# Moving the three-part bf16 cutting of the modulation weights from the last branch to the MLP's modulation round, with new pace, batch and homes

A Trainium2 kernel in Tile, reviewed for correctness before it was run.

## The reference

~~~python
import jax, jax.numpy as jnp
from jax import lax
import numpy as np
D_MODEL = 2048
BATCH = 1
SEQ = 256
DEPTH = 1
DEC_BATCH = 8
DEC_SEQ = 1
PAST_LEN = 2048
PAGE_SIZE = 128
N_BRANCH = 3
BRANCH_WIDTH = D_MODEL // 2
SGU_GROUPS = 8
SGU_CHUNK = 128
SGU_GROUP_WIDTH = BRANCH_WIDTH // SGU_GROUPS
HG_HEADS = 8
HG_DK = BRANCH_WIDTH // HG_HEADS
HG_DV = BRANCH_WIDTH // HG_HEADS
GLA_HEADS = 4
GLA_DK_TOTAL = BRANCH_WIDTH // 2
GLA_DK = GLA_DK_TOTAL // GLA_HEADS
GLA_DV = BRANCH_WIDTH // GLA_HEADS
GLA_RANK = 16
GLA_TAU = 16.0
D_FF = 4 * D_MODEL
REC_CHUNK = 64
EPS = 1e-6
IN_SPLITS = (2 * BRANCH_WIDTH, BRANCH_WIDTH, BRANCH_WIDTH, BRANCH_WIDTH, BRANCH_WIDTH, GLA_DK_TOTAL, GLA_DK_TOTAL, BRANCH_WIDTH, BRANCH_WIDTH, GLA_RANK, N_BRANCH * D_MODEL)
IN_WIDTH = sum(IN_SPLITS)
kernel_name = 'hybrid_sgu_hgrn2_gla_decoder_step'
def rmsnorm(x, g):
    xf = x.astype(jnp.float32)
    y = xf * lax.rsqrt(jnp.mean(xf * xf, axis=-1, keepdims=True) + EPS)
    return (y * g.astype(jnp.float32)).astype(x.dtype)
def layernorm(x, g, b):
    xf = x.astype(jnp.float32)
    mu = jnp.mean(xf, axis=-1, keepdims=True)
    xc = xf - mu
    y = xc * lax.rsqrt(jnp.mean(xc * xc, axis=-1, keepdims=True) + EPS)
    return (y * g.astype(jnp.float32) + b.astype(jnp.float32)).astype(x.dtype)
def head_rmsnorm(o, g):
    y = o * lax.rsqrt(jnp.mean(o * o, axis=-1, keepdims=True) + EPS)
    return y * g.astype(jnp.float32)
def gated_linear_recurrence(q, k, v, log_f, s0):
    B, T, H, _ = q.shape
    dv = v.shape[-1]
    C = min(REC_CHUNK, T)
    n = -(-T // C)
    pad = n * C - T
    def prep(a):
        a = jnp.pad(a.astype(jnp.float32), ((0, 0), (0, pad), (0, 0), (0, 0)))
        return a.reshape(B, n, C, H, a.shape[-1]).transpose(1, 0, 2, 3, 4)
    qs, ks, vs, ls = prep(q), prep(k), prep(v), prep(log_f)
    causal = jnp.tril(jnp.ones((C, C), dtype=bool))[None, :, :, None, None]
    def step(S, inp):
        qc, kc, vc, lc = inp
        b = jnp.cumsum(lc, axis=1)
        diff = b[:, :, None] - b[:, None, :]
        decay = jnp.exp(jnp.where(causal, diff, -jnp.inf))
        att = jnp.einsum('bthd,bshd,btshd->bhts', qc, kc, decay)
        o = jnp.einsum('bhts,bshv->bthv', att, vc) + jnp.einsum('bthd,bhdv->bthv', qc * jnp.exp(b), S)
        b_last = b[:, -1]
        S = jnp.exp(b_last)[..., None] * S + jnp.einsum('bshd,bshv->bhdv', kc * jnp.exp(b_last[:, None] - b), vc)
        return S, o
    S, os_ = lax.scan(step, s0.astype(jnp.float32), (qs, ks, vs, ls))
    o = os_.transpose(1, 0, 2, 3, 4).reshape(B, n * C, H, dv)[:, :T]
    return o, S
def spatial_gating(u, v, w_s, b_s):
    B, T, G, e = v.shape
    n = -(-T // SGU_CHUNK)
    pad = n * SGU_CHUNK - T
    vp = jnp.pad(v, ((0, 0), (0, pad), (0, 0), (0, 0))).reshape(B, n, SGU_CHUNK, G, e)
    mask = jnp.tril(jnp.ones((SGU_CHUNK, SGU_CHUNK), dtype=v.dtype))
    s = jnp.einsum('gnm,bcmge->bcnge', w_s * mask, vp) + b_s.T[:, :, None]
    s = s.reshape(B, n * SGU_CHUNK, G, e)[:, :T]
    return u * s
def hgrn_lower_bounds(hg_lb):
    p = jax.nn.softmax(hg_lb.astype(jnp.float32), axis=0)
    return jnp.maximum(jnp.cumsum(p, axis=0) - p[0:1], 0.0)
def trunk(x, c, s_hg, s_gla, p):
    B, T, _ = x.shape
    lb_all = hgrn_lower_bounds(p['hg_lb'])
    hg_states, gla_states, v_rows = [], [], []
    offsets = [int(o) for o in np.cumsum(IN_SPLITS)[:-1]]
    for l in range(DEPTH):
        mod = jax.nn.silu(c) @ p['w_ada'][l] + p['b_ada'][l]
        sh1, sc1, gt1, sh2, sc2, gt2 = jnp.split(mod[:, None, :], 6, axis=-1)
        h = rmsnorm(x, p['g_pre_mix'][l]) * (1.0 + sc1) + sh1
        z = h @ p['w_in'][l]
        (z_uv, hq, hf, hi, hg, gq, gk, gv, gr, glr, z_gate) = jnp.split(z, offsets, axis=-1)
        uv = jax.nn.gelu(z_uv)
        u, v = jnp.split(uv, 2, axis=-1)
        v = layernorm(v, p['sgu_ln_g'][l], p['sgu_ln_b'][l])
        v_rows.append(v)
        y_a = spatial_gating(u.reshape(B, T, SGU_GROUPS, SGU_GROUP_WIDTH), v.reshape(B, T, SGU_GROUPS, SGU_GROUP_WIDTH), p['sgu_w_s'][l], p['sgu_b_s'][l]).reshape(B, T, BRANCH_WIDTH)
        lb = lb_all[l].reshape(HG_HEADS, HG_DK)
        zf = hf.astype(jnp.float32).reshape(B, T, HG_HEADS, HG_DK)
        log_f = jnp.logaddexp(jnp.log(lb), jnp.log1p(-lb) + jax.nn.log_sigmoid(zf))
        k_hg = (1.0 - lb) * jax.nn.sigmoid(-zf)
        q_hg = jax.nn.silu(hq.astype(jnp.float32)).reshape(B, T, HG_HEADS, HG_DK)
        o_hg, S_hg = gated_linear_recurrence(q_hg, k_hg, hi.reshape(B, T, HG_HEADS, HG_DV), log_f, s_hg[l])
        y_b = (head_rmsnorm(o_hg, p['hg_norm_g'][l]).reshape(B, T, BRANCH_WIDTH) * jax.nn.silu(hg.astype(jnp.float32))).astype(x.dtype)
        log_a = jax.nn.log_sigmoid((glr @ p['gla_w_up'][l] + p['gla_b_up'][l]).astype(jnp.float32)) / GLA_TAU
        q_g = gq.reshape(B, T, GLA_HEADS, GLA_DK)
        k_g = gk.reshape(B, T, GLA_HEADS, GLA_DK).astype(jnp.float32) * (GLA_DK ** -0.5)
        o_g, S_g = gated_linear_recurrence(q_g, k_g, gv.reshape(B, T, GLA_HEADS, GLA_DV), log_a.reshape(B, T, GLA_HEADS, GLA_DK), s_gla[l])
        y_c = (head_rmsnorm(o_g, p['gla_norm_g'][l]).reshape(B, T, BRANCH_WIDTH) * jax.nn.silu(gr.astype(jnp.float32))).astype(x.dtype)
        gates = jax.nn.sigmoid(z_gate).reshape(B, T, N_BRANCH, D_MODEL)
        branches = (y_a, y_b, y_c)
        merged = gates[:, :, 0] * (branches[0] @ p['w_branch'][l, 0])
        for n_b in range(1, N_BRANCH):
            merged = merged + gates[:, :, n_b] * (branches[n_b] @ p['w_branch'][l, n_b])
        out = merged @ p['w_out'][l]
        x = x + gt1 * rmsnorm(out, p['g_post_mix'][l])
        h2 = rmsnorm(x, p['g_pre_mlp'][l]) * (1.0 + sc2) + sh2
        y2 = jnp.square(jax.nn.relu(h2 @ p['w_mlp_up'][l])) @ p['w_mlp_down'][l]
        x = x + gt2 * rmsnorm(y2, p['g_post_mlp'][l])
        hg_states.append(S_hg)
        gla_states.append(S_g)
    return x, jnp.stack(hg_states), jnp.stack(gla_states), jnp.stack(v_rows)
def setup_inputs(seed: int = 0) -> dict:
    key = jax.random.key(seed)
    ks = jax.random.split(key, 32)
    def nrm(k, shape, scale):
        return jax.random.normal(k, shape, jnp.float32) * scale
    def gain(k, shape):
        return 1.0 + 0.1 * jax.random.normal(k, shape, jnp.float32)
    return {
        'x_prompt': nrm(ks[0], (BATCH, SEQ, D_MODEL), 1.0),
        'x_sample': nrm(ks[1], (DEC_BATCH, DEC_SEQ, D_MODEL), 1.0),
        'state_hgrn': nrm(ks[2], (DEPTH, DEC_BATCH, HG_HEADS, HG_DK, HG_DV), 0.5),
        'state_gla': nrm(ks[3], (DEPTH, DEC_BATCH, GLA_HEADS, GLA_DK, GLA_DV), 0.5),
        'c_prompt': nrm(ks[4], (BATCH, D_MODEL), 1.0),
        'c_sample': nrm(ks[5], (DEC_BATCH, D_MODEL), 1.0),
        'w_ada': nrm(ks[6], (DEPTH, D_MODEL, 6 * D_MODEL), 0.5 * D_MODEL ** -0.5),
        'b_ada': nrm(ks[7], (DEPTH, 6 * D_MODEL), 0.01),
        'g_pre_mix': gain(ks[8], (DEPTH, D_MODEL)),
        'g_post_mix': gain(ks[9], (DEPTH, D_MODEL)),
        'g_pre_mlp': gain(ks[10], (DEPTH, D_MODEL)),
        'g_post_mlp': gain(ks[11], (DEPTH, D_MODEL)),
        'w_in': nrm(ks[12], (DEPTH, D_MODEL, IN_WIDTH), D_MODEL ** -0.5),
        'sgu_ln_g': gain(ks[13], (DEPTH, BRANCH_WIDTH)),
        'sgu_ln_b': nrm(ks[14], (DEPTH, BRANCH_WIDTH), 0.01),
        'sgu_w_s': nrm(ks[15], (DEPTH, SGU_GROUPS, SGU_CHUNK, SGU_CHUNK), SGU_CHUNK ** -0.5),
        'sgu_b_s': gain(ks[16], (DEPTH, SGU_GROUPS, SGU_CHUNK)),
        'hg_lb': nrm(ks[17], (DEPTH, BRANCH_WIDTH), 1.0),
        'hg_norm_g': gain(ks[18], (DEPTH, HG_DV)),
        'gla_w_up': nrm(ks[19], (DEPTH, GLA_RANK, GLA_DK_TOTAL), GLA_RANK ** -0.5),
        'gla_b_up': nrm(ks[20], (DEPTH, GLA_DK_TOTAL), 0.1),
        'gla_norm_g': gain(ks[21], (DEPTH, GLA_DV)),
        'w_branch': nrm(ks[22], (DEPTH, N_BRANCH, BRANCH_WIDTH, D_MODEL), BRANCH_WIDTH ** -0.5),
        'w_out': nrm(ks[23], (DEPTH, D_MODEL, D_MODEL), D_MODEL ** -0.5),
        'w_mlp_up': nrm(ks[24], (DEPTH, D_MODEL, D_FF), D_MODEL ** -0.5),
        'w_mlp_down': nrm(ks[25], (DEPTH, D_FF, D_MODEL), D_FF ** -0.5),
    }
def reference(x_prompt, x_sample, state_hgrn, state_gla, c_prompt, c_sample, w_ada, b_ada, g_pre_mix, g_post_mix, g_pre_mlp, g_post_mlp, w_in, sgu_ln_g, sgu_ln_b, sgu_w_s, sgu_b_s, hg_lb, hg_norm_g, gla_w_up, gla_b_up, gla_norm_g, w_branch, w_out, w_mlp_up, w_mlp_down):
    params = {
        'w_ada': w_ada, 'b_ada': b_ada,
        'g_pre_mix': g_pre_mix, 'g_post_mix': g_post_mix,
        'g_pre_mlp': g_pre_mlp, 'g_post_mlp': g_post_mlp,
        'w_in': w_in, 'sgu_ln_g': sgu_ln_g, 'sgu_ln_b': sgu_ln_b,
        'sgu_w_s': sgu_w_s, 'sgu_b_s': sgu_b_s,
        'hg_lb': hg_lb, 'hg_norm_g': hg_norm_g,
        'gla_w_up': gla_w_up, 'gla_b_up': gla_b_up, 'gla_norm_g': gla_norm_g,
        'w_branch': w_branch, 'w_out': w_out,
        'w_mlp_up': w_mlp_up, 'w_mlp_down': w_mlp_down,
    }
    zero_hg = jnp.zeros((DEPTH, BATCH, HG_HEADS, HG_DK, HG_DV), jnp.float32)
    zero_gla = jnp.zeros((DEPTH, BATCH, GLA_HEADS, GLA_DK, GLA_DV), jnp.float32)
    y_prompt, hgrn_prompt, gla_prompt, _ = trunk(x_prompt, c_prompt, zero_hg, zero_gla, params)
    y_sample, hgrn_sample, gla_sample, sgu_v_sample = trunk(x_sample, c_sample, state_hgrn, state_gla, params)
    return (y_prompt, y_sample, hgrn_prompt, gla_prompt, hgrn_sample, gla_sample, sgu_v_sample)
_drawn_inputs = setup_inputs
def setup_inputs(seed=0):
    import zlib
    import numpy as np
    out = dict(_drawn_inputs(seed))
    spreads = {}
    factors = {'sgu_ln_b': 5.788, 'sgu_b_s': 2.796, 'hg_norm_g': 3.735, 'gla_norm_g': 3.447}
    for name, (base, spread) in spreads.items():
        noise = np.random.default_rng([zlib.crc32(name.encode()), seed]).standard_normal(out[name].shape)
        drawn = base * np.exp(spread * noise) if base else spread * noise
        out[name] = __import__('jax').numpy.asarray(drawn.astype(out[name].dtype))
    for name, factor in factors.items():
        out[name] = (out[name] * factor).astype(out[name].dtype)
    return out
~~~

## The kernel before

This version passed the check below.

Parts that the change does not touch are left out, as marked.

~~~python
from contextlib import ExitStack
import concourse.bass as bass
import concourse.tile as tile
from concourse import mybir
from concourse._compat import with_exitstack
F32 = mybir.dt.float32
F32R = mybir.dt.float32r
I32 = mybir.dt.int32
BF16 = mybir.dt.bfloat16
AF = mybir.ActivationFunctionType
ALU = mybir.AluOpType
PSUM = bass.MemoryType.PSUM
DRAM = bass.MemoryType.DRAM
P = 128
D = 2048
KT = D // P
NP = 256
NS = 8
NT = NP + NS
NC = 1 + NS
BW = 1024
FF = 8192
EPS = 1e-6
GLA_TAU = 16.0
RANK = 16
GLA_SCALE = 128.0 ** -0.5
LEVELS = (16, 8, 4, 2, 1)
KC = 4
CW = 256
RAW_BUFS = 4
ADA_RAW = 2
SPLIT_BUFS = 6
NBLK = 28
CHUNKS = (2, 2, 4, 4, 4)
RATES = ((1.8, 0.5), (1.6, 0.5), (1.25, 0.5), (1.0, 0.5))
ST_BUFS = 4
VB_BUFS = 2
N_PRE = 6
PRE_AT = (2, 3, 4)
ADA_BATCH = 4
ADA_LEAD = 3
PAIRED = 72
LOAD_AHEAD = 5
SPLIT_AHEAD = 2
N_BRANCH = 3
READY = object()
SLOT_WAIT = 4
HELD_OWED = 1.0
LEVELS_HELD = 3
FETCHED = 4
UPDATE_RATE = 9.0
AGE = 2
ADA_LAND = 4
# ... lines 54 to 62 left out
):
    nc = tc.nc
    V, S, T = nc.vector, nc.scalar, nc.tensor
    cp = ctx.enter_context(tc.tile_pool(name="cp", bufs=1))
    blkp = ctx.enter_context(tc.tile_pool(name="blkp", bufs=NBLK))
    rawp = ctx.enter_context(tc.tile_pool(name="rawp", bufs=RAW_BUFS))
    splp = ctx.enter_context(tc.tile_pool(name="splp", bufs=SPLIT_BUFS))
    tp = ctx.enter_context(tc.tile_pool(name="tp", bufs=2))
    dp = ctx.enter_context(tc.tile_pool(name="dp", bufs=1, space=DRAM))
    pmm = ctx.enter_context(tc.tile_pool(name="pmm", bufs=2, space=PSUM))
    psm = ctx.enter_context(tc.tile_pool(name="psm", bufs=3, space=PSUM))
    pada = ctx.enter_context(tc.tile_pool(name="pada", bufs=1, space=PSUM))
# ... lines 75 to 78 left out
    def blk(shape=None, dt=F32):
        shape = shape or [P, 4, NT]
        return blkp.tile(shape, dt, tag="b", name=nm("b"))
    def sm(shape=None):
        return psm.tile(shape or [P, 512], F32, tag="sm", name=nm("sm"))
    def tmp(shape, tag, bufs=2):
        return tp.tile(shape, F32, tag=tag, name=nm(tag), bufs=bufs)
    def const(shape, name, dt=F32):
        return cp.tile(shape, dt, tag=name, name=name)
# ... lines 88 to 247 left out
    class Rounds:
        def __init__(self):
            self.todo, self.ws, self.done, self.at = [], [], None, 0
            self.pace, self.batch = 5, 1
            self.thirds, self.cuts, self.cut_at, self.over, self.homes = False, [], 0, 0, []
        def load(self, place=None):
            r, k = self.todo.pop(0)
            ws = []
            for i in range(2):
                if place or self.ws:
                    w = blk([P, 1024])
                else:
                    w = rawp.tile([P, 1024], F32, tag="araw", name=nm("araw"), bufs=ADA_RAW)
# ... lines 261 to 263 left out
            parts = []
            if self.thirds:
                self.cuts.append((now[0], self.cut(ws, parts)))
            else:
# ... lines 268 to 270 left out
        def home(self):
            h = self.homes.pop(0) if self.homes else "b"
            self.homes += [h] if h != "b" or self.homes else []
            if h == "att":
                return att.rearrange("p h d -> p (h d)").bitcast(BF16).rearrange("p (i n) -> p i n", i=2)
            if h == "b":
                return blk([P, 2, 1024], BF16)
            return [tp.tile([P, 1024], BF16, tag=h, name=nm(h), bufs=ST_BUFS if h == "st" else VB_BUFS) for _ in range(2)]
# ... lines 279 to 300 left out
        def goal(self):
            return self.batch + (self.extra if any(len(x[3]) == 1 for x in self.ws) else 0)
        def may_load(self):
            if not self.todo:
                return False
            if not self.thirds:
                return not self.full()
            return len(self.ws) < self.goal() or len(self.ws) == self.goal() and len(self.cuts) <= self.over
        def full(self):
            if not self.ws:
                return False
            left = sum(1 for t in self.todo if t[0] == self.ws[0][0])
            if not self.thirds:
                return len(self.ws) >= self.batch or left == 0
            return self.ready() >= self.goal() or left == 0 and not self.cuts
        def due(self):
# ... lines 317 to 322 left out
        def tick(self):
            if self.cuts and now[0] >= self.cuts[0][0] + ADA_LAND:
                self.cut_next()
            if self.may_load() and now[0] >= self.at + self.pace:
                self.load()
        def steps(self, n=None):
            done, self.done = self.done, None
            n = self.ready() if n is None else n
            for r, k, _, parts in self.ws[:n]:
                if k == 0:
                    self.acc = pada.tile([P, 512], F32, tag="ada", name=nm("ada"))
# ... lines 334 to 341 left out
            if done:
# ... lines 343 to 350 left out
                )
                if self.thirds:
                    for p in range(1, 3):
                        add(out, out, rows[:, :, :, p * NC:(p + 1) * NC])
        def drain(self):
            while self.todo or self.ws or self.done:
# ... lines 357 to 360 left out
                else:
                    self.steps()
    rounds = Rounds()
    now = [0]
    class Queue:
# ... lines 366 to 426 left out
    class First:
# ... lines 428 to 439 left out
        def steps(self, b):
            if b == 0:
                self.acc = pada.tile([P, 512], F32, tag="ada", name=nm("ada"))
# ... lines 443 to 445 left out
        def wide(self, b, end):
            if b == 0:
                self.acc = pada.tile([P, 512], F32, tag="ada", name=nm("ada"))
# ... lines 449 to 513 left out
    FB = 1024
    NFB = FF // FB
# ... lines 516 to 548 left out
    class Stream:
        def __init__(self, items):
            self.items, self.raw, self.parts, self.at = items, {}, {}, 0
        def load(self, i):
            w, k, n, c0, width = self.items[i]
            if i < PAIRED and n == 4:
# ... lines 555 to 557 left out
                for h in range(2):
                    if spare:
                        t = rawp.tile([P, 2, 2 * width], F32, tag="araw", name=nm("araw"), bufs=ADA_RAW)
                    else:
                        t = rawp.tile([P, 2, 2 * width], F32, tag="raw", name=nm("raw"))
# ... lines 563 to 567 left out
            t = rawp.tile([P, n, width], F32, tag="raw", name=nm("raw"))
# ... lines 569 to 572 left out
        def split(self, i):
            n, width = self.items[i][2], self.items[i][4]
            h = n // 2
            for raw in self.raw.pop(i):
                hi = splp.tile([P, h, width], F32R, tag="whi", name=nm("whi"))
# ... lines 578 to 582 left out
                lo = splp.tile([P, h, width], F32R, tag="wlo", name=nm("wlo"))
# ... lines 584 to 632 left out
    def slot():
# ... lines 634 to 656 left out
        if sv:
# ... lines 658 to 660 left out
            for h in range(4):
                for i, (_, _, b, sts) in enumerate(sv):
                    T.matmul(po[32 * h:32 * h + 32, :], qm[:, h, b, :], sts[h // nh][:, h % nh, :], start=i == 0, stop=i == len(sv) - 1)
        if rounds.due():
            rounds.steps()
        for pl, x in zip(pls, lv):
            x[4](pl)
# ... lines 668 to 670 left out
    def background():
# ... lines 672 to 679 left out
        if wait and any(x[1][0].i == 2 for x in samples):
            wait += 2
        if rounds.due() and (wait or now[0] >= rounds.at + rounds.pace) or wait >= SLOT_WAIT:
            slot()
        rounds.tick()
    def new_acc():
        return pmm.tile([P, 2, 512], F32, tag="mm", name=nm("mm"))
# ... lines 687 to 710 left out
    for i in range(2):
        for base, dst, fn in ((2048, HQ, AF.Silu), (3072, HF, None), (4096, HI, None)):
            for g in range(2):
                begin.append((base + 512 * i + g * CW, dst, i, g, fn))
    rounds.todo += [(r, k) for r in (2, 3, 4) for k in range(KT)]
    rounds.batch = 2
    consts_a = []
    def const_a(src):
# ... lines 719 to 790 left out
    for raw in stream[0].raw.pop(0):
        hi = splp.tile([P, 1, 512], F32R, tag="whi", name=nm("whi"))
        lo = splp.tile([P, 1, 512], F32R, tag="wlo", name=nm("wlo"))
# ... lines 794 to 844 left out
    for ci, n in enumerate(CHUNKS):
        final = ci == len(CHUNKS) - 1
        gn = 4 // n
        for gi in range(len(begin) // gn):
# ... lines 849 to 873 left out
            if final:
                if gi % 8 == 0:
                    rounds.steps()
                if gi % 4 == 0:
                    rounds.load()
                if gi % 3 == 0 and srcs_a:
                    const_a(srcs_a.pop(0))
# ... lines 881 to 909 left out
    def mixer_a():
# ... lines 911 to 927 left out
        for v in vtk:
            st = tmp([P, 2, 6], "bst", 1)
            for i in range(2):
                V.bn_stats(st[:, i, :], v[:, i * 512:(i + 1) * 512])
            ag = tmp([P, 2], "bag", 1)
            V.bn_aggr(ag, st)
            rs = tmp([P, 1], "lnr", 1)
            rstd_small(ag[:, 1:2], 1.0, rs)
# ... lines 936 to 1000 left out
    def log_sigmoid(out, z, a):
# ... lines 1002 to 1008 left out
        yield
    att = const([P, 8, P], "att")
    nc.gpsimd.memset(att, 0.0)
    kept = const([P, 3, 2, 4 * NS], "kept")
    vs_d = dp.tile([3, 8 * NS, P], F32, tag="vs_d", name="vs_d")
    class Group:
        pass
    def hg_group(i):
        G = Group()
# ... lines 1018 to 1049 left out
    def gla_group():
        G = Group()
# ... lines 1052 to 1081 left out
    def samples_r(G):
# ... lines 1083 to 1091 left out
        def fetch(b, h):
            odd = fetched[0] % 3 == 2
            fetched[0] += 1
            st = tmp([P, nh, dv], "vbc" if odd else "st", VB_BUFS if odd else ST_BUFS)
            nc.gpsimd.dma_start(st, G.s_in(b, h, nh))
            ahead.append((st, now[0]))
        for s in steps[0:2]:
            fetch(*s)
# ... lines 1100 to 1145 left out
    def mixer_r(G):
        dv = G.dv
        nj, nh = dv // P, 512 // dv
        W = 4 * dv
# ... lines 1150 to 1193 left out
        for m in (32, 64):
# ... lines 1195 to 1209 left out
            def put(ps, m=m):
                if m == 32:
                    S.copy(att[0:32, :, 32:64], ps[0:32])
                    S.copy(att[64:96, :, 96:128], ps[64:96])
                else:
                    S.copy(att[0:64, :, 64:128], ps[0:64])
            levels.append((now[0], e, e, m, put))
        cv = v4(c, P)
# ... lines 1218 to 1237 left out
        for b in range(4):
            r = slice(32 * b, 32 * b + 32)
            S.copy(att[r, :, r], a32[r])
        yield
        kt = blk([P, 2, 512])
# ... lines 1243 to 1267 left out
        for hf in range(2):
            for h0 in range(0, 4, nh):
                ps = sm([P, nh, dv])
                for i in range(nh):
                    h = h0 + i
                    if hf == 0:
                        T.matmul(ps[:, i, :], att[:, 2 * h, :], vr(0, h), start=True, stop=True)
                    else:
                        T.matmul(ps[:, i, :], attx[:, h, :], vr(0, h), start=True, stop=False)
                        T.matmul(ps[:, i, :], att[:, 2 * h + 1, :], vr(1, h), start=False, stop=True)
                yield
                S.copy(ot[h0 // nh][:, hf, :].rearrange("p (h v) -> p h v", h=nh), ps)
# ... lines 1280 to 1302 left out
    def states():
        todo = [(G, b, h) for G in Gs for b in range(NS) for h in range(0, 4, 512 // G.dv)]
        ahead, done = [], []
        def fetch(G, b, h):
            nj, nh = G.dv // P, 512 // G.dv
            st, v = tmp([P, nh, G.dv], "st", ST_BUFS), tmp([P, 4, P], "vbc", VB_BUFS)
            nc.gpsimd.dma_start(st, G.s_in(b, h, nh))
            r0 = 4 * nj * b + h * nj
            nc.gpsimd.dma_start(v, vs_d[G.i, r0:r0 + 4, :].partition_broadcast(P))
            ahead.append((st, v.rearrange("p (h j) v -> p h (j v)", h=nh)))
        def token():
            nc.gpsimd.tensor_copy(tmp([P, 16], "sa")[:, 0:1], paced[0])
# ... lines 1315 to 1321 left out
        for n, (G, b, h) in enumerate(todo):
            nh = 512 // G.dv
            st, v = ahead.pop(0)
            for half in range(2):
                yield lambda: paced[0] is not None
                token()
                hs = range(half * nh // 2, (half + 1) * nh // 2)
                fk = tmp([P, 16], "sx")[:, 0:nh].rearrange("p (c i) -> p c i", c=2)
                nc.gpsimd.tensor_copy(fk, kept[:, G.i].rearrange("p c (h b) -> p c h b", h=4)[:, :, h + hs[0]:h + hs[-1] + 1, b])
                write()
                for j, i in enumerate(hs):
                    S.activation(st[:, i, :], st[:, i, :], AF.Copy, scale=fk[:, 0, j:j + 1])
                    V.scalar_tensor_tensor(st[:, i, :], v[:, i, :], fk[:, 1, j:j + 1], st[:, i, :], ALU.mult, ALU.add)
                if half == 0 and n + 1 < len(todo):
                    fetch(*todo[n + 1])
            done.append((G.s_out(b, h, nh), st))
        yield lambda: paced[0] is not None
        token()
        write()
    def finish(*which):
        ends = []
        for i in which:
            bg.drain(gens[i])
            G = Gs[i]
            while not hasattr(G, "os"):
                bs.drain(bs.g[0])
            ends += [(G.os[:, j * P:(j + 1) * P], G.o[j]) for j in range(G.dv // P)]
        ps = sm([P, len(ends), 4, 32])
        for j, (rows, _) in enumerate(ends):
            T.transpose(ps[:, j].rearrange("p h c -> p (h c)"), rows, ident)
        for j, (_, o) in enumerate(ends):
            V.tensor_copy(o[:, :, NP:NT], ps[:, j, :, 0:NS])
    gens, Gs = [], []
    for i in range(2):
        Gs.append(hg_group(i))
        gens.append(mixer_r(Gs[i]))
        bg.g.append(gens[i])
    rate[:] = RATES[0]
    Gs.append(gla_group())
    gens.append(mixer_r(Gs[2]))
    bg.g.append(gens[2])
    mg = [None] * 4
    mh, ml = [], []
    def yparts(ys):
        h, l = [], []
        for y in ys:
            a, b = blk(dt=F32R), blk(dt=F32R)
            split(y, a, b)
            h.append(a)
            l.append(b)
            bg.owed -= 0.8
        return tiles(h), tiles(l)
    def branch(n, parts):
        for m in range(8):
            if m == 0:
                yh, yl = parts()
            z = zin(9232 + n * D + m * CW)
            gt = tmp([P, 2, NT], "gt")
            S.activation(gt, z, AF.Tanh, scale=0.5)
            pr = linear(w_branch[0, n], 0, 8, m * CW, CW, yh, yl)
            if n == 0 and m % 2 == 0:
                mg[m // 2] = blk()
            dst = pair(mg[m // 2], m % 2)
            if n == 0:
                V.scalar_tensor_tensor(dst, gt, 1.0, pr, ALU.add, ALU.mult)
            else:
                V.scalar_tensor_tensor(gt, gt, 1.0, pr, ALU.add, ALU.mult)
                add(dst, dst, gt)
            if n == 2 and m % 2 == 1:
                a, b = blk(dt=F32R), blk(dt=F32R)
                S.activation(a, mg[m // 2], AF.Copy, scale=0.5)
                V.scalar_tensor_tensor(b, mg[m // 2], 0.5, a.bitcast(F32), ALU.mult, ALU.subtract)
                mh.append(a)
                ml.append(b)
    def gate_tiles(c0):
        out = [blk(), blk()]
        for s in range(4):
            z = zin(c0 + s * CW)
            gt = pair(out[s // 2], s % 2)
            S.activation(gt, z, AF.Tanh, scale=0.5)
            V.scalar_tensor_tensor(gt, gt, 1.0, z, ALU.add, ALU.mult)
        return out
    def parts_a():
        bg.drain(gen_a)
        return yparts(uT)
    def parts_b(gates):
        finish(0, 1)
        for i in range(2):
            o = Gs[i].o[0]
            V.scalar_tensor_tensor(o, o, hgnT, gates[i], ALU.mult, ALU.mult)
        return yparts([Gs[0].o[0], Gs[1].o[0]])
    def parts_c(gates):
        finish(2)
        h, l = [], []
        for j, o in enumerate(Gs[2].o):
            for hd in range(4):
                g = gates[hd // 2][:, 2 * (hd % 2) + j, :]
                V.scalar_tensor_tensor(o[:, hd, :], o[:, hd, :], glanT[:, j:j + 1], g, ALU.mult, ALU.mult)
            a, b = blk(dt=F32R), blk(dt=F32R)
            split(o, a, b)
            h.append(a)
            l.append(b)
            bg.owed -= 0.8
        return (lambda k: h[k % 2][:, k // 2, :]), (lambda k: l[k % 2][:, k // 2, :])
    rate[:] = RATES[1]
    branch(0, parts_a)
    gates_b = gate_tiles(5120)
    rounds.batch = 2
    branch(1, lambda: parts_b(gates_b))
    rate[:] = RATES[2]
    rounds.pace, rounds.batch, rounds.thirds = 2, 3, True
    rounds.over, rounds.extra, rounds.homes = 1, 1, ["st", "st", "vbc", "att"]
    assert hasattr(Gs[2], "o")
    three_parts_of_c()
    gates_c = gate_tiles(8192)
    rate[:] = RATES[3]
    branch(2, lambda: parts_c(gates_c))
    order.__exit__(None, None, None)
    G1 = const([P, KT, NC], "G1")
    mul(G1, mod[:, 2 * KT:3 * KT, :], gpostT.unsqueeze(2).to_broadcast([P, KT, NC]))
    x1 = [[blk([P, 1024]) for _ in range(2)] for _ in range(2)]
    for t in range(2):
        for hf in range(2):
            nc.gpsimd.dma_start(x1[t][hf], x_prompt[0, t * P:(t + 1) * P, hf * 1024:(hf + 1) * 1024])
    sqacc = tmp([P, NT], "a32", 1)
    gs = tmp([P, KT, NS], "os0", 1)
    def gated(m, src, Gv):
        k = 2 * m
        sq = tmp([P, 2, NT], "vt")
        g = tmp([P, 2, NT], "gt")
        if m < 7:
            S.activation(sq, src, AF.Square)
        else:
            S.activation(sq[:, 0, :], src[:, 0, :], AF.Square)
        V.tensor_scalar(g[:, 1, 0:NP], src[:, 1, 0:NP], Gv[:, k + 1, 0:1], None, ALU.mult)
        if m == 7:
            S.activation(sq[:, 1, :], src[:, 1, :], AF.Square)
        S.activation(g[:, 0, 0:NP], src[:, 0, 0:NP], AF.Copy, scale=Gv[:, k, 0:1])
        if m == 0:
            add(sqacc, sq[:, 0, :], sq[:, 1, :])
        else:
            add(sqacc, sqacc, sq[:, 0, :])
            add(sqacc, sqacc, sq[:, 1, :])
        mul(gs[:, k:k + 2, :], src[:, :, NP:NT], Gv[:, k:k + 2, 1:NC])
        return g
    def in_rows(rows, t, m):
        c0 = (m % 4) * CW
        return rows[t][m // 4][:, c0:c0 + CW].rearrange("p (m f) -> p m f", m=2)
    def products(m, t, g, pt):
        V.scalar_tensor_tensor(g[:, 1, 0:CW].rearrange("p (m f) -> p m f", m=2), in_rows(x1, t, m), 1.0, pt[:, t], ALU.mult, ALU.mult,
                               accum_out=sums[:, 0, t, m:m + 1])
    def squares(m, t, g, pt):
        S.activation(g[:, 0, 0:CW].rearrange("p (m f) -> p m f", m=2), pt[:, t], AF.Square, accum_out=sums[:, 1, t, m:m + 1])
    def put_rows(m, pt, rows):
        S.copy(in_rows(rows, 0, m), pt[:, 0])
        V.tensor_copy(in_rows(rows, 1, m), pt[:, 1])
    def block_rows(m, g):
        pt = to_tokens(g)
        for t in range(2):
            products(m, t, g, pt)
        put_rows(m, pt, og)
        for t in range(2):
            squares(m, t, g, pt)
    def norms():
        ps = sm([P, 2 + NS])
        for t in range(2):
            T.matmul(ps[:, t:t + 1], sqacc[:, t * P:(t + 1) * P], ones[:, 0:1], start=True, stop=True)
        T.matmul(ps[:, 2:2 + NS], ones, sqacc[:, NP:NT], start=True, stop=True)
        r = tmp([P, 2 + NS], "nr", 1)
        rstd_sqrt(ps, 1.0 / D, r)
        return r
    order = tc.manual_schedule(engines={mybir.EngineType.PE})
    order.__enter__()
    og = [[blk([P, 1024]) for _ in range(2)] for _ in range(2)]
    mH, mL = tiles(mh), tiles(ml)
    sums = tmp([P, 2, 2, NS], "fs")
    pre = Rounds()
    pre.todo = [(5, k) for k in range(KT)]
    for m in range(7):
        if m in PRE_AT:
            n = N_PRE // len(PRE_AT)
            for _ in range(n):
                pre.load(True)
        z = linear(w_out[0], 0, KT, m * CW, CW, mH, mL)
        g = gated(m, z, G1)
        later.append((now[0], lambda m=m, g=g: block_rows(m, g)))
        if m == 6:
            S.activation(tmp([P, 1], "srr", 1), sqacc[:, 0:1], AF.Sqrt)
    Q = nc.gpsimd
    sp = tmp([P, 2, KT, NS], "os2", 1)
    Q.tensor_tensor(sp[:, 0, 0:14], gs[:, 0:14], xsT[:, 0:14], op=ALU.mult)
    Q.tensor_tensor(sp[:, 1, 0:14], gs[:, 0:14], gs[:, 0:14], op=ALU.mult)
    s = stream[0]
    za, zb = new_acc(), new_acc()
    zt = [za[:, 0, 0:NT], zb[:, 0, 0:NT]]
    def tile_products(m, parts, k0):
        for j in range(4):
            k = k0 + j
            a, b = (p[:, j % 2, m * P:(m + 1) * P] for p in parts[j // 2])
            T.matmul(zt[m], a, mH(k), start=k == 0, stop=False)
            T.matmul(zt[m], a, mL(k), start=False, stop=False)
            T.matmul(zt[m], b, mH(k), start=False, stop=k == KT - 1)
    pieces = []
    for k in (0, 4):
        pieces.append(s.next()[1])
        tile_products(0, pieces[-1], k)
    for k in (0, 4):
        tile_products(1, pieces[k // 4], k)
        s.ahead()
        background()
    rounds.drain()
    rounds = pre
    A2 = const([P, KT, NC], "A2")
    V.scalar_tensor_tensor(A2, mod[:, 4 * KT:5 * KT, :], 1.0, gpre2T.unsqueeze(2).to_broadcast([P, KT, NC]), ALU.add, ALU.mult)
    B2 = mod[:, 3 * KT:4 * KT, :]
    order.__exit__(None, None, None)
    order = tc.manual_schedule(engines={mybir.EngineType.PE, mybir.EngineType.DVE, mybir.EngineType.Activation, mybir.EngineType.Pool})
    order.__enter__()
    got = [s.parts.pop(s.at), s.parts.pop(s.at + 1)]
    s.at += 2
    sq = tmp([P, 2, NT], "vt")
    g = tmp([P, 2, NT], "gt")
# ... lines 1544 to 1578 left out
    def pieces_of(i):
        for raw in s.raw.pop(i):
            hi = splp.tile([P, 1, 2 * CW], F32R, tag="whi", name=nm("whi"))
            lo = splp.tile([P, 1, 2 * CW], F32R, tag="wlo", name=nm("wlo"))
# ... lines 1583 to 1596 left out
    T.matmul(psl, ones, sp[:, :, 14:16, :], start=True, stop=True)
    rounds.steps(3)
    r1 = tmp([P, 2 + NS], "nr", 1)
    xx, aa = tmp([P, 16], "sx")[:, 0:2 + NS], tmp([P, 16], "sa")[:, 0:2 + NS]
    S.activation(r1, ps, AF.Sqrt, scale=1.0 / D, bias=eps)
    square_tile(1, pts[0], late[:, 1, 0:1])
    product_tile(1, 1, pts[1], late[:, 0, 1:2])
    V.tensor_scalar(xx, ps, 1.0 / D, EPS, ALU.mult, ALU.add)
    V.reciprocal(r1, r1)
    square_tile(1, pts[1], late[:, 1, 1:2])
    mul(aa, r1, r1)
    product_tile(1, 0, pts[0], late[:, 0, 0:1])
    V.scalar_tensor_tensor(aa, aa, -0.5, xx, ALU.mult, ALU.mult)
    for k in range(2):
        add(both[:, :, 2:2 + NS], both[:, :, 2:2 + NS], psl[:, :, k])
    V.scalar_tensor_tensor(r1, aa, 1.5, r1, ALU.add, ALU.mult)
    add(both[:, :, 0:2], both[:, :, 0:2], late)
    for t in range(2):
        put_tile(1, t, pts[t])
    rounds.steps(2)
    xa = tmp([P, KT, NS], "xsn", 1)
    Q.tensor_tensor(gs, gs, r1[:, 2:2 + NS].unsqueeze(1).to_broadcast([P, KT, NS]), op=ALU.mult)
    Q.tensor_tensor(xsT, xsT, gs, op=ALU.add)
    Q.tensor_tensor(xa, xsT, A2[:, :, 1:NC], op=ALU.mult)
    q = tmp([P, 2 + NS], "rr", 1)
    mul(q, both[:, 1], r1)
    V.scalar_tensor_tensor(q, both[:, 0], 2.0, q, ALU.mult, ALU.add)
    mul(q, q, r1)
    add(q, q, xx0)
    V.tensor_scalar(q, q, 0.0, None, ALU.max)
    r2 = tmp([P, 2 + NS], "rr0", 1)
    part = [blk([P, 512]) for _ in range(2)]
    S.activation(part[0], og[0][0][:, 512:1024], AF.Copy, scale=r1[:, 0:1])
    rstd_sqrt(q, 1.0 / D, r2)
    S.activation(part[1], og[1][0][:, 512:1024], AF.Copy, scale=r1[:, 1:2])
    dg = tmp([P, 2, P], "gt")
    for t in range(2):
        S.activation(dg[:, t, :], ident, AF.Copy, scale=r2[:, t:t + 1])
    dg1 = tmp([P, 2, P], "gt")
    for t in range(2):
        V.tensor_scalar(dg1[:, t, :], ident, r2[:, t:t + 1], r1[:, t:t + 1], ALU.mult, ALU.mult)
    Q.tensor_tensor(xa, xa, r2[:, 2:2 + NS].unsqueeze(1).to_broadcast([P, KT, NS]), op=ALU.mult)
    Q.tensor_tensor(xa, xa, B2[:, :, 1:NC], op=ALU.add)
    h2h, h2l = [blk(dt=F32R) for _ in range(4)], [blk(dt=F32R) for _ in range(4)]
    def residual(q, t, c0=0, n=512):
        cs = slice(q % 2 * 512 + c0, q % 2 * 512 + c0 + n)
        x = x1[t][q // 2][:, cs]
        V.scalar_tensor_tensor(x, og[t][q // 2][:, cs], r1[:, t:t + 1], x, ALU.mult, ALU.add)
    def scaled(q, t):
        rows = tmp([P, 4, P], "gt")
        S.activation(rows.rearrange("p k f -> p (k f)"), x1[t][q // 2][:, q % 2 * 512:q % 2 * 512 + 512], AF.Copy, scale=r2[:, t:t + 1])
        return rows
    def sample_columns(q):
        hs, ls = (h[q][:, :, NP:NT] for h in (h2h, h2l))
        Q.tensor_copy(hs, xa[:, 4 * q:4 * q + 4, :])
        Q.tensor_tensor(ls, xa[:, 4 * q:4 * q + 4, :], hs.bitcast(F32), op=ALU.subtract)
    def on_dve(k, dst, src):
        V.tensor_scalar(dst, src, A2[:, k, 0:1], B2[:, k, 0:1], ALU.mult, ALU.add)
    def on_act(k, dst, src):
        S.activation(dst, src, AF.Identity, scale=A2[:, k, 0:1], bias=B2[:, k, 0:1])
    def first_quad():
        sample_columns(0)
        for t in range(2):
            Q.tensor_tensor(x1[t][0][:, 512:1024], x1[t][0][:, 512:1024], part[t], op=ALU.add)
        pks = [sm([P, NP]), sm([P, NP])]
        pair2 = sm([P, 2, NP])
        pks += [pair2[:, i, :] for i in range(2)]
        for k in range(4):
            for t in range(2):
                T.matmul(pks[k][:, t * P:(t + 1) * P], x1[t][0][:, k * P:(k + 1) * P], dg[:, t, :], start=True, stop=False)
                T.matmul(pks[k][:, t * P:(t + 1) * P], og[t][0][:, k * P:(k + 1) * P], dg1[:, t, :], start=False, stop=True)
        va, vb = tmp([P, 2, NT], "vt"), tmp([P, 2, NT], "vt")
        hi, lo = (h[0][:, :, 0:NP] for h in (h2h, h2l))
        third = list(pieces_of(s.at + 2))
        S.copy(third[0][1], third[0][0])
        for raw, h, l in nxt:
            sub(l, raw, h.bitcast(F32))
        on_act(0, va[:, 0, 0:NP], pks[0])
        S.copy(hi[:, 0], va[:, 0, 0:NP])
        on_dve(1, va[:, 1, 0:NP], pks[1])
        sub(lo[:, 0], va[:, 0, 0:NP], hi[:, 0].bitcast(F32))
        S.copy(hi[:, 1], va[:, 1, 0:NP])
        S.copy(third[1][1], third[1][0])
        sub(lo[:, 1], va[:, 1, 0:NP], hi[:, 1].bitcast(F32))
        for i in range(2):
            on_act(2 + i, vb[:, i, 0:NP], pks[2 + i])
        for raw, h, l in third:
            sub(l, raw, h.bitcast(F32))
        s.parts[s.at + 1] = [(h, l) for _, h, l in nxt]
        s.parts[s.at + 2] = [(h, l) for _, h, l in third]
        split(vb[:, :, 0:NP], hi[:, 2:4], lo[:, 2:4])
    def quad(q, rows):
        sample_columns(q)
        pss = []
        for i2 in range(2):
            ps = sm([P, 2, NP])
            for i in range(2):
                for t in range(2):
                    T.transpose(ps[:, i, t * P:(t + 1) * P], rows[t][:, 2 * i2 + i, :], ident)
            pss.append(ps)
        va, vb = tmp([P, 2, NT], "vt"), tmp([P, 2, NT], "vt")
        for i in range(2):
            on_dve(4 * q + i, va[:, i, 0:NP], pss[0][:, i, :])
            on_act(4 * q + 2 + i, vb[:, i, 0:NP], pss[1][:, i, :])
        if q < 3:
            residual(q + 1, 0)
        split(va[:, :, 0:NP], h2h[q][:, 0:2, 0:NP], h2l[q][:, 0:2, 0:NP])
        split(vb[:, :, 0:NP], h2h[q][:, 2:4, 0:NP], h2l[q][:, 2:4, 0:NP])
        if q < 3:
            residual(q + 1, 1)
            return [scaled(q + 1, 0)]
    first_quad()
    rows = [scaled(1, t) for t in range(2)]
    rate[:] = (0.0, 0.0)
    rounds.pace, rounds.batch = 3, 4
    G2 = const([P, KT, NC], "G2")
    h2H, h2L = tiles(h2h), tiles(h2l)
    def begin_up(rows):
        accs = [new_acc(), new_acc()]
        for k in range(0, KT, 2):
            late = k % 4 == 0 and k + 4 < KT
            granule(w_mlp_up[0], 0, 2, 0, 2 * CW, accs, h2H, h2L, k, k == 0, k + 2 == KT, not late)
            if late:
                rows = quad(k // 4 + 1, rows)
                s.ahead()
            elif k % 4 == 2 and rows:
                rows.append(scaled(k // 4 + 2, 1))
            elif k == 14:
                for t in range(2):
                    residual(0, t)
            if k >= 8:
                background()
        return [a[:, :, 0:NT] for a in accs]
    def up(f, zs=()):
        ah, al = [], []
        for m in range(FB // CW):
            z = zs[m] if m < len(zs) else linear(w_mlp_up[0], 0, KT, f * FB + m * CW, CW, h2H, h2L)
            rl = tmp([P, 2, NT], "vt")
            S.activation(rl, z, AF.Relu)
            paced[0] = rl[:, 0, 0:1]
            if m % 2 == 0:
                ah.append(blk(dt=F32R))
                al.append(blk(dt=F32R))
            a, b = pair(ah[-1], m % 2), pair(al[-1], m % 2)
            sq = tmp([P, 2, NT], "gt")
            S.activation(a, rl, AF.Square)
            mul(sq, rl, rl)
            sub(b, sq, a.bitcast(F32))
        return tiles(ah), tiles(al)
    y2 = [blk() for _ in range(4)]
    yt = None
    gs2 = []
    def rows_out(ms):
        for (m, _), pt in zip(ms, [to_tokens(g) for _, g in ms]):
            put_rows(m, pt, yt)
    def down(f, ah, al):
        for m in range(8 if f < NFB - 1 else 7):
            z = linear(w_mlp_down[0], f * (FB // P), FB // P, m * CW, CW, ah, al)
            dst = pair(y2[m // 2], m % 2)
            if f == 0:
                S.copy(dst, z)
            else:
                add(dst, dst, z)
            paced[0] = dst[:, 0, 0:1]
            if f == NFB - 1:
                g = gated(m, dst, G2)
                gs2.append((m, g))
                if m % 2 or m == 6:
                    later.append((now[0], lambda ms=tuple(gs2): rows_out(ms)))
                    gs2.clear()
    zs = begin_up(rows)
    order.__exit__(None, None, None)
    order = tc.manual_schedule(engines={mybir.EngineType.PE, mybir.EngineType.Pool})
    order.__enter__()
    pend = up(0, zs)
    bs.g.append(states())
    paced[0] = None
    rate[:] = (0.0, UPDATE_RATE)
    for f in range(NFB):
        nxt = up(f + 1) if f + 1 < NFB else None
        if f == NFB - 1:
            rounds.drain()
            assert not bs.g
            mul(G2, mod[:, 5 * KT:6 * KT, :], gpost2T.unsqueeze(2).to_broadcast([P, KT, NC]))
            yt = [[blk([P, 1024]) for _ in range(2)] for _ in range(2)]
        down(f, *pend)
        if nxt:
            pend = nxt
    order.__exit__(None, None, None)
    order = tc.manual_schedule(engines={mybir.EngineType.PE, mybir.EngineType.DVE, mybir.EngineType.Activation})
    order.__enter__()
    Q = nc.gpsimd
    by_pe = [(0, 1, 0), (1, 1, 0), (1, 0, 0)]
    sums_pe = {}
    def piece(rows, t, hf, c0):
        return rows[t][hf][:, c0:c0 + 512]
    za, zb = new_acc(), new_acc()
    zt = [za[:, 0, 0:NT], zb[:, 0, 0:NT]]
    xh, xl = pend
    s = stream[0]
    got = [s.parts.pop(s.at), s.parts.pop(s.at + 1)]
    s.at += 2
    def last_products(m, i):
        o = zt[m]
        for j in range(4):
            a, b = (p[:, j % 2, m * P:(m + 1) * P] for p in got[i][j // 2])
            T.matmul(o, a, xh(4 * i + j), start=i + j == 0, stop=False)
            T.matmul(o, a, xl(4 * i + j), start=False, stop=False)
            T.matmul(o, b, xh(4 * i + j), start=False, stop=i == 1 and j == 3)
    sq = tmp([P, 2, NT], "vt")
    g = tmp([P, 2, NT], "gt")
    def gated_tile(i):
        k = 14 + i
        d = y2[3][:, 2 + i, :]
        for c in (slice(0, NT),) if i == 0 else (slice(P, NT), slice(0, P)):
            add(d[:, c], d[:, c], zt[i][:, c])
            S.activation(sq[:, i, c], d[:, c], AF.Square)
        V.tensor_scalar(g[:, i, 0:NP], d[:, 0:NP], G2[:, k, 0:1], None, ALU.mult)
        mul(gs[:, k:k + 1, :], y2[3][:, 2 + i:3 + i, NP:NT], G2[:, k:k + 1, 1:NC])
    def rows_tile(i):
        for t in range(2):
            T.transpose(pt[:, (2 * i + t) * P:(2 * i + t + 1) * P], g[:, i, t * P:(t + 1) * P], ident)
    def first_part(i):
        p = by_pe[i]
        sums_pe[p] = [za[:, 1, 0:256], za[:, 0, 0:256]] if i == 0 else [zb[:, 1, :]] if i == 1 else [sm()]
# ... lines 1822 to 1886 left out
_INS = ['x_prompt', 'x_sample', 'state_hgrn', 'state_gla', 'c_prompt', 'c_sample', 'w_ada', 'b_ada', 'g_pre_mix', 'g_post_mix', 'g_pre_mlp', 'g_post_mlp', 'w_in', 'sgu_ln_g', 'sgu_ln_b', 'sgu_w_s', 'sgu_b_s', 'hg_lb', 'hg_norm_g', 'gla_w_up', 'gla_b_up', 'gla_norm_g', 'w_branch', 'w_out', 'w_mlp_up', 'w_mlp_down']
_OUTS = [(1, 256, 2048), (8, 1, 2048), (1, 1, 8, 128, 128), (1, 1, 4, 128, 256), (1, 8, 8, 128, 128), (1, 8, 4, 128, 256), (1, 8, 1, 1024)]
# ... lines 1889 to 1903 left out
def kernel(**inputs):
# ... lines 1905 to 1913 left out
    for name, a in given:
        a = _np.ascontiguousarray(a)
        arrays[f"in_{name}_dram"] = a
        args.append(nc.dram_tensor(f"in_{name}_dram", a.shape, _mybir.dt.from_np(a.dtype), kind="ExternalInput").ap())
    for i, shape in enumerate(_OUTS):
        args.append(nc.dram_tensor(f"out_{i}_dram", shape, _mybir.dt.float32, kind="ExternalOutput").ap())
# ... lines 1920 to 1924 left out
~~~

## The change

The modulation rounds multiply the conditioning vector by `w_ada`, either directly in fp32 or with each weight tile cut into three bf16 parts. The change returns the rounds that run beside branch 2 to the direct form, four tiles to a batch. It uses the cut form for what remains of round 5, beside the MLP, where cheaper modulation products should leave the tensor engine more time. The state update now owns `st` and `vbc`, so the cut parts go to the idle `att` constant and to two ordinary blocks.

~~~diff
--- before.py
+++ after.py
@@ -1428,10 +1428,9 @@
     gates_b = gate_tiles(5120)
     rounds.batch = 2
     branch(1, lambda: parts_b(gates_b))
     rate[:] = RATES[2]
-    rounds.pace, rounds.batch, rounds.thirds = 2, 3, True
-    rounds.over, rounds.extra, rounds.homes = 1, 1, ["st", "st", "vbc", "att"]
+    rounds.pace, rounds.batch = 4, 4
     assert hasattr(Gs[2], "o")
     three_parts_of_c()
     gates_c = gate_tiles(8192)
     rate[:] = RATES[3]
@@ -1707,9 +1706,10 @@
             return [scaled(q + 1, 0)]
     first_quad()
     rows = [scaled(1, t) for t in range(2)]
     rate[:] = (0.0, 0.0)
-    rounds.pace, rounds.batch = 3, 4
+    rounds.pace, rounds.batch, rounds.thirds = 2, 3, True
+    rounds.over, rounds.extra, rounds.homes = 0, 0, ["att", "b", "b"]
     G2 = const([P, KT, NC], "G2")
     h2H, h2L = tiles(h2h), tiles(h2l)
     def begin_up(rows):
         accs = [new_acc(), new_acc()]
~~~

## The check

The check is the build for the chip, then a run in the instruction-level simulator with its race detector on. The run must end, and the outputs must be finite and agree with the reference within bounds. The ways it can end:

A. it passes
B. a data race: two accesses to the same memory (SBUF, PSUM or DRAM) that nothing orders, a PSUM bank conflict among them
C. a semaphore race: a wait that different increments can meet, or an increment or clear that is not ordered with a wait and can change what the wait sees
D. deadlock or hang: instructions wait on each other for ever, whether the build finds the cycle, the simulator stops, or the run times out
E. NaN or inf turns up in an output or on the way
F. wrong values: finite, but they differ from the reference by more than the check allows
G. a read of memory that was never written or still holds another tile's data, or an access out of bounds
H. the build refuses the kernel: no space, an operand or instruction that the hardware rules do not allow, or a check of the builder such as low-precision accumulation
I. the chip stops the program with an error

## The review, before the run

**Block slots (tag "b", `NBLK = 28`): highest risk.**
- From the MLP on, `x1` holds 4 slots and `h2h`/`h2l` hold 8.
- Each `up` adds 2 `ah` and 2 `al`. `up(f + 1)` runs before `down(f, *pend)`, so 8 of these are live together: 20 in all.
- `down(0)` then adds the four `y2` blocks, one for every two `m`. That makes 24, and none of the older ones is released before `down(0)` ends.

A cut item takes two raw tiles, `w = blk([P, 1024])`, whenever `self.ws` is not empty. The old four-entry home list with a batch of three and `over = 1` suggests one home per item, with the other parts left in the raw tiles. Three items then need 6 raw blocks plus two "b" homes, which is 8.

With `over = 0`, `may_load` still admits a fourth item once all three are cut. After the first batch `ws` never empties, so `araw` no longer helps. The peak is 10. After its first batch, the old code needed at most about 6: four items, the first in `araw`.

So the batches of three must be over before `y2` appears: 20 + 8 = 28 just fits, and 21 + 8 does not.

Ticks, counted from the first `background()` in `begin_up`:
- `begin_up` covers 0–3, `up(0)` 4–11, `up(1)` 12–27, and `down(0)` starts at 28.
- Six tiles were preloaded, so ten remain, in batches of three.
- A cut waits `ADA_LAND = 4` ticks, and `tick` advances only one cut step per call.
- At two steps per item, the ninth item takes its home near tick 26. The count is exactly 28, and the steps come near 29.
- At three steps per item, that home is asked for near tick 34, after `y2[0]` and `y2[1]`, with about 30 blocks wanted.

In the slow case `rounds.steps()` stands in PE manual order before the end of `down(0)`. The steps wait for a cut, the cut waits for a slot, and the slot is released only by later PE work. The `pmm` tiles (`bufs=2`) also fill while `y2` waits. That is a cycle. The number of yields in `cut` is not shown, but a copy, a subtraction and a further split over two halves make more than two likely.

**`att` as a home.** It is one constant, so a second write before the first item's product would corrupt it. The fourth item reuses it, but its cut starts at least four ticks after its load. The batch's steps should be due about two ticks after that load. It looks safe by a small margin.

**Mixed accumulator.** Round 5 starts with fp32 steps and ends with cut parts in the same `acc`. The Trainium skill's PSUM page says a write sets bits for its columns over the whole quadrant, so a narrow first write would leave stale rows for a wider one. The old version probably switched inside round 4, by tick count, and passed. This is safe if the fp32 form is padded.

**Parts of c.** `three_parts_of_c()` still runs before branch 2, and its result must now live through the MLP. This is safe if it is a constant; its storage is not shown.

**First rounds.** About 14 of 48 tiles remain at the change. At pace 4 that is about 56 ticks, against 64 in `gates_c` and branch 2. They finish before the twelve blocks of `pre.load(True)` fill the pool. Block use there is no greater than before.

**Others found safe.**
- `extra` is not set in `__init__`, but it is assigned before `goal()` can read it.
- The home list rotates correctly with repeated "b".
- `[P, 2, 1024]` bf16 is 4096 bytes and fits a 4224-byte block.
- `st` and `vbc` are left to `states()`.
- `rounds.drain()` still precedes the use of `mod[:, 5 * KT:6 * KT, :]`.
- Three bf16 parts carry about 24 bits, so precision holds.
- Tile supplies the semaphores.

Least trust: the block count where round 5's last full batch meets the start of `down(0)`.

A 0.39, B 0.01, C 0.01, D 0.49, E 0.02, F 0.04, G 0.02, H 0.02, I 0.00
Forecast: D.

## The result

The version deadlocked.

~~~text
DeadlockException: Deadlock detected!
Tile b_2451_14867 (needed by I-16514, InstTensorCopy from kernel.py::1757) is waiting for a slot of tag 'b' of pool 'blkp' (bufs=28); all of that tag's slots are held by b_2201_13433, b_2202_13434, b_2203_13435, b_2204_13436, b_2431_14808, b_2432_14809, b_2433_14810, b_2434_14811, b_2435_14812, b_2436_14813, b_2437_14814, b_2438_14815, b_2450_14866, b_2519_15241, b_2520_15242, b_2546_15398, b_2547_15399, b_2602_15736, b_2603_15737, b_2658_16055, b_2659_16056, b_2679_16176, b_2680_16178, b_2698_16304, b_2699_16306, b_2713_16386, b_2714_16389, b_2715_16391.
Tile mm_2749_16596 (needed by I-16597, InstMatmult from kernel.py::612) is waiting for a slot of tag 'mm' of pool 'pmm' (bufs=2); all of that tag's slots are held by mm_2721_16429, mm_2736_16515.
Tile whi_2750_16621 (needed by I-16623, InstTensorCopy from kernel.py::96) is waiting for a slot of tag 'whi' of pool 'splp' (bufs=6); all of that tag's slots are held by whi_2731_16503, whi_2733_16507, whi_2737_16540, whi_2739_16544, whi_2744_16584, whi_2746_16588.
Tile raw_2763_16678 (needed by I-16679, InstDMACopy from kernel.py::571) is waiting for a slot of tag 'raw' of pool 'rawp' (bufs=4); all of that tag's slots are held by raw_2735_16511, raw_2741_16548, raw_2748_16592, raw_2754_16629.
If the tiles on a line above must be live at the same time, raise bufs= for their tag or give some of them another tag.
  line 1920, in kernel: with _tile.TileContext(nc) as tc:
~~~

## The repair

A later version passed the same check. Against the failing version:

~~~diff
--- before.py
+++ after.py
@@ -1701,20 +1701,20 @@
             residual(q + 1, 0)
         split(va[:, :, 0:NP], h2h[q][:, 0:2, 0:NP], h2l[q][:, 0:2, 0:NP])
         split(vb[:, :, 0:NP], h2h[q][:, 2:4, 0:NP], h2l[q][:, 2:4, 0:NP])
         if q < 3:
             residual(q + 1, 1)
             return [scaled(q + 1, 0)]
     first_quad()
     rows = [scaled(1, t) for t in range(2)]
     rate[:] = (0.0, 0.0)
-    rounds.pace, rounds.batch, rounds.thirds = 2, 3, True
-    rounds.over, rounds.extra, rounds.homes = 0, 0, ["att", "b", "b"]
+    rounds.pace, rounds.batch, rounds.thirds = 2, 2, True
+    rounds.over, rounds.extra, rounds.homes = 0, 1, ["att", "b"]
     G2 = const([P, KT, NC], "G2")
     h2H, h2L = tiles(h2h), tiles(h2l)
     def begin_up(rows):
         accs = [new_acc(), new_acc()]
         for k in range(0, KT, 2):
             late = k % 4 == 0 and k + 4 < KT
             granule(w_mlp_up[0], 0, 2, 0, 2 * CW, accs, h2H, h2L, k, k == 0, k + 2 == KT, not late)
             if late:
                 rows = quad(k // 4 + 1, rows)
~~~

## Why

**Where it stops.** Counting back from the marker "lines 1822 to 1886", line 1757 is `S.copy(dst, z)`, the `f == 0` arm of `down`. The two hunks change the line count by −1 and +1, so the numbering still holds there. `y2 = [blk() for _ in range(4)]` makes four consecutive tiles. `b_2450` holds a slot and `b_2451` waits, so the waiter is `y2[1]`, first written at `m == 2`.

**The 28 holders, by tile number:**
- `b_2201` to `b_2204` are the four `x1` blocks, in use for longer than this point.
- `b_2431` to `b_2438` are the eight `h2h` and `h2l` blocks, read by every later `up`.
- `b_2450` is `y2[0]`.
- The pairs 2519/2520, 2546/2547, 2602/2603 and 2658/2659 fit the `ah` and `al` blocks of `up(0)` and `up(1)`. `up(f + 1)` runs before `down(f, *pend)`, so all eight are live.
- Seven are left: 2679/2680, 2698/2699, 2713 and 2714/2715.

That is 4 + 8 + 1 + 8 + 7 = 28, and `y2[1]` is the 29th. The pairs with numbers two apart fit `load`, which makes two `blk([P, 1024])` tiles with one instruction between them. So the seven read as three raw pairs plus one "b" home from `["att", "b", "b"]`. This is inferred from the numbering.

**Why nothing frees a slot.** In code order the seven stand before I-16514, so they got their slots first. As far as the printed code shows, they are given up after the `rounds.steps()` that multiplies them.

With `batch = 3` those steps wait until three items are ready. The third pair carries number 16389, shortly before I-16514. It must first age `ADA_LAND = 4` ticks and then be cut, so its batch's steps come later in the code.

The waiting copy keeps one `mm` tile. `mm_2736_16515`, made right after it, fits the `m == 3` product, whose copy also goes to `y2[1]`. With both `pmm` buffers held, the matmul I-16597 cannot start. TensorE is in manual order, so everything behind it stands still, the steps included if the ticks fall as the numbers suggest.

So `y2[1]` waits for round-5 blocks, those wait for the steps, the steps wait behind I-16597, and I-16597 waits for the copy into `y2[1]`. The `whi` and `raw` lines of the message are the weight stream backing up behind this.

**The cause** is therefore `rounds.pace, rounds.batch, rounds.thirds = 2, 3, True` with `["att", "b", "b"]`, placed beside the MLP where 20 blocks are already fixed and `y2` adds more.

**The repair** sets `batch = 2`, `extra = 1` and homes `["att", "b"]`. Two cut items need at most four raw blocks and one "b" home (once both are cut, `may_load` can still admit a third item's raw pair), and their steps fall due without a third load and cut, so the blocks come back sooner. The shorter home list gives each pair one "b" instead of sometimes two.

By `goal()`, `extra = 1` applies only while an item with a single part is in `ws`. If a preloaded item is left uncut, it keeps the goal at three for that first batch, as before. `over = 0`, `pace = 2` and `thirds` are unchanged. So is the other hunk, `rounds.pace, rounds.batch = 4, 4`, which the passing version keeps and which is not the fault.

This lowers the real demand on the pool and does not hide a check. The numbers are still tuned to this schedule, and no run shows how much margin is left. Whether the batch size alone or the homes alone would do is not run. `cut`, `due` and `cut_next` are left out, so the exact tick of each cut is not settled.

## On a chip

No program reaches a chip, because the build finds the cycle of slots and stops. The same waits put in by hand would be an unsatisfiable set of dependencies, which the Trainium skill's page "Debugging Trainium Hangs" lists among the usual causes of a hang. That a chip would hang here is inferred, not run.

## The review in hindsight

The forecast was right, and so was its ground. The deciding step was counting 20 fixed blocks at the start of `down(0)` and then writing "20 + 8 = 28 just fits, and 21 + 8 does not". It also saw that the `pmm` tiles (`bufs=2`) fill while `y2` waits.

Two details were off. The review made the home of a cut the waiter, near "about 30 blocks wanted". In the build the waiter was `y2[1]` itself, the 29th block, with seven round-5 blocks held and apparently only one "b" home taken. By the message, the steps also seem to lie behind the stuck matmul rather than waiting at the head of TensorE's order for a cut.

"Six tiles were preloaded, so ten remain" leaves out `rounds.steps(3)` and `rounds.steps(2)`. Those printed lines use five of the six, so one more item may enter the batches. The 0.39 given to a pass came from the number of steps in `cut`, which is left out.

## What to carry to other kernels

When background work moves to another phase, add its peak of slots to what that phase already holds, trip by trip, and include tiles made early but first written late, such as `y2`. A batch that is multiplied only when full keeps all its slots until the last member is ready, so check that the freeing instruction does not wait, directly or behind other work in manual order, for the first new tile of that tag that would find no free slot. On an engine in manual order, one instruction waiting for a slot also holds up all later work on that engine, which may include the work that would have freed it.
